# A change to a kernel

A Trainium2 kernel in raw Bass. Each change is traced through the code before it is run; then its result is given, and at the end why.

## The inputs

From the reference program:

~~~python
D_MODEL = 1024
BATCH = 1
SEQ = 512
DEPTH = 1
RET_HEADS = 4
RET_DK = 64
RET_DV = 128
RET_CHUNK = 128
DSA_HEADS = 8
DSA_KV_HEADS = 2
DSA_HD = 64
IDX_HEADS = 8
IDX_HD = 64
TOPK_MAX = 256
Q_BLOCK = 128
N_EXPERTS = 32
TOP_K = 4
D_EXPERT = D_MODEL
SWIGLU_LIMIT = 7.0
SWIGLU_ALPHA = 1.702
MOE_BLOCK = 128
EPS = 1e-6
RET_W = RET_HEADS * RET_DV
DSA_W = DSA_HEADS * DSA_HD
MIX_W = RET_W + DSA_W
IN_SPLITS = (RET_HEADS * RET_DK,
             RET_HEADS * RET_DK,
             RET_W,
             RET_W,
             DSA_HEADS * DSA_HD,
             DSA_KV_HEADS * DSA_HD,
             DSA_KV_HEADS * DSA_HD,
             IDX_HEADS * IDX_HD,
             IDX_HD,
             IDX_HEADS)
IN_COLS = sum(IN_SPLITS)
kernel_name = 'hybrid_retention_dsa_moe_layer'
_drawn_inputs = setup_inputs
def setup_inputs(seed: int = 0) -> dict:
    key = jax.random.key(seed)
    ks = jax.random.split(key, 16)
    f32 = jnp.float32
    def nrm(k, shape, scale):
        return jax.random.normal(k, shape, f32) * scale
    return {
        'x': nrm(ks[0], (BATCH, SEQ, D_MODEL), 1.0),
        'c': nrm(ks[1], (BATCH, D_MODEL), 1.0),
        'ada_w': nrm(ks[2], (DEPTH, D_MODEL, 6 * D_MODEL), 0.5 * D_MODEL ** -0.5),
        'ada_b': nrm(ks[3], (DEPTH, 6 * D_MODEL), 0.02),
        'norm1_g': 1.0 + nrm(ks[4], (DEPTH, D_MODEL), 0.02),
        'w_in': nrm(ks[5], (DEPTH, D_MODEL, IN_COLS), D_MODEL ** -0.5),
        'mix_scale': 1.0 + nrm(ks[6], (DEPTH, MIX_W), 0.02),
        'w_o': nrm(ks[7], (DEPTH, MIX_W, D_MODEL), MIX_W ** -0.5),
        'norm2_g': 1.0 + nrm(ks[8], (DEPTH, D_MODEL), 0.02),
        'router_w': nrm(ks[9], (DEPTH, D_MODEL, N_EXPERTS), D_MODEL ** -0.5),
        'router_b': nrm(ks[10], (DEPTH, N_EXPERTS), 0.01),
        'w_gu': nrm(ks[11], (DEPTH, N_EXPERTS, D_MODEL, 2 * D_EXPERT), D_MODEL ** -0.5),
        'b_gu': nrm(ks[12], (DEPTH, N_EXPERTS, 2 * D_EXPERT), 0.01),
        'w_down': nrm(ks[13], (DEPTH, N_EXPERTS, D_EXPERT, D_MODEL), D_EXPERT ** -0.5),
        'b_down': nrm(ks[14], (DEPTH, N_EXPERTS, D_MODEL), 0.01),
        'final_g': 1.0 + nrm(ks[15], (D_MODEL,), 0.02),
    }
def setup_inputs(seed=0):
    import zlib
    import numpy as np
    out = dict(_drawn_inputs(seed))
    spreads = {}
    factors = {'norm1_g': 3.105,
     'mix_scale': 6.937,
     'norm2_g': 11.527,
     'router_b': 21.462,
     'b_gu': 43.538,
     'b_down': 180.167,
     'final_g': 22.802}
    for name, (base, spread) in spreads.items():
        noise = np.random.default_rng([zlib.crc32(name.encode()), seed]).standard_normal(out[name].shape)
        drawn = base * np.exp(spread * noise) if base else spread * noise
        out[name] = __import__('jax').numpy.asarray(drawn.astype(out[name].dtype))
    for name, factor in factors.items():
        out[name] = (out[name] * factor).astype(out[name].dtype)
    return out
~~~

## The kernel

This version passes the check below. Parts that the changes do not touch are left out, as marked.

~~~python
import math
from contextlib import ExitStack
import numpy as np
import concourse.bass as bass
from concourse import mybir
ALU = mybir.AluOpType
ACT = mybir.ActivationFunctionType
AX = mybir.AxisListType
F32 = mybir.dt.float32
F32R = mybir.dt.float32r
BF16 = mybir.dt.bfloat16
I32 = mybir.dt.int32
U32 = mybir.dt.uint32
P = 128
D = 1024
S = 512
T = S // P
KD = D // P
# ... lines 19 to 23 left out
E = 32
K = 4
# ... lines 26 to 30 left out
OVER = (S * K) // (CAP + 1)
# ... lines 32 to 42 left out
GU, DN = 8, 4
CHUNKS = GU + DN
PARTS = 4
HALF = SLOT // 2
AHEAD = 4
# ... lines 48 to 67 left out
AFTER_MIX = [f"o{t}{q}" for t in range(T - 1) for q in range(2)] + ["l0", "o30", "c0", "l1", "o31"]
AFTER_MIX += ["c1", "l2", "l3", "c2", "c3"]
D_ = {name: D_WO + n for n, name in enumerate(AFTER_MIX)}
# ... lines 71 to 76 stand in the diff
H_DVE = 5
def build(nc, x, c, ada_w, ada_b, norm1_g, w_in, mix_scale, w_o, norm2_g, router_w, router_b,
          w_gu, b_gu, w_down, b_down, final_g, out):
    x = x.rearrange("b s d -> (b s) d")
    out = out.rearrange("b s d -> (b s) d")
    ada_w, w_in, w_o, router_w = ada_w[0], w_in[0], w_o[0], router_w[0]
    w_gu, b_gu, w_down, b_down = w_gu[0], b_gu[0], w_down[0], b_down[0]
    xn2_dram = nc.dram_tensor("xn2_rows", (S, D), F32, kind="Internal").ap()
# ... lines 85 to 91 stand in the diff
        def sb(name, shape, dt=F32):
            return ctx.enter_context(nc.sbuf_tensor(name, shape, dt))
        def sem(name):
            return ctx.enter_context(nc.semaphore(name))
        banks = ctx.enter_context(nc.psum_tensor("bank", [P, 4096], F32))
        bank = [banks[:, 512 * i:512 * i + 512] for i in range(8)]
        ring = sb("ring", [P, SLOTS * SLOT])
        xs = sb("xs", [P, T, D])
# ... lines 100 to 102 left out
        def view(at, *dims):
            n = int(np.prod(dims))
            assert at + n <= AREA, (at, dims)
            v = area[:, at:at + n]
            if len(dims) == 2:
                v = v.rearrange("p (a b) -> p a b", a=dims[0])
            if len(dims) == 3:
                v = v.rearrange("p (a b c) -> p a b c", a=dims[0], b=dims[1])
            return v
# ... lines 112 to 143 left out
        isq = view(11264, 2 * K, P)
        isl = view(12288, 2 * K, P)
# ... lines 146 to 150 left out
        uc = view(11264, D)
        ys = view(12288, D)
        sg = view(13312, D)
# ... lines 154 to 160 stand in the diff
        dist = sb("dist", [P, S])
        future = sb("future", [P, S])
        iota_p = dist[:, 0:P]
        after = dist[:, P:2 * P]
        vec_in = view(0, P)[0:72, :]
        eid = sb("eid", [P, 1])
        tok4 = sb("tok4", [P, T * K])
# ... lines 168 to 187 left out
        idxf = sb("idxf", [P, T * K])
        dgate = sb("dgate", [P, T, K])
        gates = sb("gates", [P, T, K])
        rank = sb("rank", [P, T * K])
        blk = sb("blk", [P, T * K])
        flag = sb("flag", [P, 1])
# ... lines 194 to 206 left out
        act_hi = nc.alloc_sbuf_tensor_at("act_hi", [P, KD, P], F32R, offset=tail_at + 4 * 5632)
        act_lo = nc.alloc_sbuf_tensor_at("act_lo", [P, KD, P], F32R, offset=tail_at + 4 * 6656)
        with ExitStack() as first:
# ... lines 210 to 224 stand in the diff
        aidx = future[:, 66:67].bitcast(U32)
        tabT = routes[:, 1280:1408]
        tab = routes[:, 1408:1536]
        dstf, empty = routes[:, 1536:1584], routes[:, 1584:1632]
        dst_i, tok_i = routes[:, 1632:1680].bitcast(I32), routes[:, 1680:1736].bitcast(I32)
# ... lines 230 to 234 left out
        hi_ready, lo_ready, chunk_used = sem("hi_ready"), sem("lo_ready"), sem("chunk_used")
# ... lines 236 to 269 left out
        first_ready, zeros_ready = sem("first_ready"), sem("zeros_ready")
        gate_diff, gate_exp = sem("gate_diff"), sem("gate_exp")
# ... lines 272 to 278 stand in the diff
        all_scattered = sem("all_scattered")
        last_rows_in = sem("last_rows_in")
        y_in = [sem(f"y_in{t}") for t in range(T)]
        gates_ready, gates_stored, gate_in = sem("gates_ready"), sem("gates_stored"), sem("gate_in")
# ... lines 283 to 320 left out
            def at(self, c):
                return self.n0 + c
# ... lines 323 to 327 left out
        class Later:
            def __init__(self, i):
                self.i = i
            def at(self, c):
                return self.i * CHUNKS + (c - DN)
# ... lines 333 to 337 left out
        def rows_of(t):
            rows = ring[:, t * K * D:(t + 1) * K * D] if t < T - 1 else ring_more[:]
            return rows.rearrange("p (k d) -> p k d", k=K)
        def half_cols(n):
            return slice((n % 2) * 512, (n % 2) * 512 + 512)
        block = ctx.enter_context(nc.Block())
        @block.sync
        def _(sp):
# ... lines 346 to 350 left out
            for t in range(T):
                sp.dma_start(xs[:, t, :], x[t * P:(t + 1) * P, :]).then_inc(x_in[t], 16)
# ... lines 353 to 407 left out
            def raw_free(period, c):
                sp.wait_ge(lo_ready, period.at(c) - (SLOTS - 1))
# ... lines 410 to 424 stand in the diff
                    if i > 0 or c >= SLOTS:
                        raw_free(period, c)
# ... lines 427 to 433 left out
            def steady(i, e, e_before):
                period = Later(i)
                for c in range(GU):
                    raw_free(period, c)
# ... lines 438 to 445 stand in the diff
            def closing(i, e_before):
                period = Later(i)
# ... lines 448 to 460 stand in the diff
            closing(E, E - 1)
            sp.wait_ge(tables_ready, 1)
            n_over = sp.value_load(over_i[0:1, 16:17], min_val=0, max_val=OVER)
            with sp.If(n_over > 0):
                e_first = sp.value_load(over_i[0:1, 0:1], min_val=0, max_val=E - 1)
                opening(E, e_first)
                with sp.Fori(E + 1, ITEMS) as i:
                    e = sp.value_load(over_i[0:1, bass.ds(i - E, 1)], min_val=0, max_val=E - 1)
                    e_before = sp.value_load(over_i[0:1, bass.ds(i - (E + 1), 1)], min_val=0, max_val=E - 1)
                    steady(i, e, e_before)
# ... lines 471 to 473 left out
            for t in range(T):
                sp.dma_start(xs[:, t, :], sum_dram[t * P:(t + 1) * P, :]).then_inc(y_in[t], 16)
            for n in range(2 * T):
                t, cols = n // 2, half_cols(n)
                sp.wait_ge(out_ready, n + 1)
                sp.dma_start(out[t * P:(t + 1) * P, cols], xs[:, t, cols]).then_inc(out_done, 16)
            sp.wait_ge(out_done, 16 * 2 * T)
        @block.gpsimd
        def _(pool):
            steps = [0]
            def done(ins):
                steps[0] += 1
                ins.then_inc(pool_step, 1)
                pool.wait_ge(pool_step, steps[0])
# ... lines 488 to 490 left out
            done(nc.gpsimd.affine_select(out=ident[:], in_=ones[:], compare_op=ALU.is_equal, fill=0.0, base=0,
# ... lines 492 to 496 left out
            done(nc.gpsimd.iota(tok4[:], pattern=[[P * K, T], [1, K]], base=1, channel_multiplier=K,
# ... lines 498 to 501 left out
            nc.gpsimd.memset(flag[0:32, :], 0.0).then_inc(consts_ready, 1)
# ... lines 503 to 524 left out
            nc.gpsimd.memset(flag[0:32, :], 0.0).then_inc(late_consts, 1)
# ... lines 526 to 531 left out
            pool.dma_start(g_row, g_dram[0].partition_broadcast(P)).then_inc(g1_in, 16)
            pool.wait_ge(act_taken, A_MIX + RH)
            pool.wait_ge(values_taken, 4)
# ... lines 535 to 549 stand in the diff
            pool.dma_start(fg_row, final_g.partition_broadcast(P)).then_inc(last_rows_in, 16)
            for t in range(T):
                pool.wait_ge(xn2_ready, t + 1)
                pool.dma_start(xn2_dram[t * P:(t + 1) * P, :], xn2[:, t, :]).then_inc(xn2_stored, 16)
                pool.wait_ge(x2_ready, 2 * t + 2)
                pool.dma_start(sum_dram[t * P:(t + 1) * P, :], xs[:, t, :]).then_inc(sum_stored, 16)
            pool.wait_ge(xn2_stored, 16 * T)
            last_token, last_row = pool.to_reg(S - 1), pool.to_reg(S * K - 1)
            def gather():
                pool.indirect_dma_start(out=xg, out_offset=None, in_=xn2_dram,
# ... lines 560 to 565 stand in the diff
                gather()
                pool.sem_clear(gidx_ready)
            pool.wait_ge(lists_ready, 1)
            take_rows(slice(1, 2))
# ... lines 570 to 573 left out
            def store(i, before):
# ... lines 575 to 580 left out
                pool.wait_ge(y_ready, i + 1)
# ... lines 582 to 585 left out
                pool.indirect_dma_start(out=sum_dram,
                                        out_offset=bass.IndirectOffsetOnAxis(ap=aidx[:, 0:1], axis=0),
                                        in_=ys, in_offset=None, bounds_check=last_token, oob_is_err=False,
                                        compute_op=ALU.add).then_inc(scattered, 16)
                pool.sem_clear(aidx_ready)
            def opening(i):
                bring(i, slice(i + 2, i + 3))
            def steady(i):
                if i is 1:
                    bring(1, slice(3, 4))
                    store(1, slice(0, 1))
# ... lines 597 to 600 left out
            def closing(i):
                store(i, slice(i - 1, i))
                pool.wait_ge(scattered, i * 16)
            opening(0)
            pool.wait_ge(gates_ready, 1)
            pool.dma_start(gate_dram.rearrange("(t p k) o -> p t (k o)", t=T, k=K), gates[:]).then_inc(gates_stored, 16)
# ... lines 607 to 620 left out
        def _(a):
            steps = [0]
            def done(ins):
                steps[0] += 1
                ins.then_inc(act_step, 1)
                a.wait_ge(act_step, steps[0])
            def copy(dst, src, scale=1.0):
                return nc.scalar.activation(dst, src, ACT.Copy, scale=scale)
# ... lines 629 to 632 left out
            for t in range(T):
                a.wait_ge(x_in[t], 16)
                done(nc.scalar.activation(xn[:, t, :], xs[:, t, :], ACT.Square, accum_out=ss[:, t:t + 1]))
            a.wait_ge(consts_ready, 1)
            copy(nmax[:, 0, 0:1], ident[:, 0:1]).then_inc(y_ready, 1)
            nc.scalar.activation(rt[:, 0:T], ss[:, 0:T], ACT.Sqrt, scale=1.0 / D, bias=epsc[:]).then_inc(rms_root, 1)
            a.wait_ge(rms_inv, 1)
            for t in range(T):
                copy(xn[:, t, :], xs[:, t, :], ri[:, t:t + 1]).then_inc(xn_ready, 1)
            j = A_VEC
            a.wait_ge(act_full, j + 1)
            copy(vecT[:], abank(j)[:, 0:72]).then_inc(act_taken, 1)
            def w_hi_part(h):
# ... lines 646 to 654 left out
                copy(split_half(w_hi, h), w_half(h)).then_inc(w_hi_ready, 1)
# ... lines 656 to 658 left out
            for k in range(KD):
# ... lines 660 to 663 left out
                else:
                    affine(h_whole[k], hbank(k)[:], a1[:, k:k + 1], modA[:, k:k + 1]).then_inc(act_taken, 1)
                    a.wait_ge(act_taken, j + 1)
                    copy(h_hi[:, k, :], h_whole[k]).then_inc(h_hi_ready, 1)
            for h in range(2, AHEAD):
                w_hi_part(h)
            def take(j, dst, scale=1.0, src=None):
                a.wait_ge(act_full, j + 1)
                copy(dst, abank(j)[:] if src is None else src, scale).then_inc(act_taken, 1)
# ... lines 673 to 701 left out
            def rows_out_of_bank(half):
                a.wait_ge(rest_used, KD * (half + 1))
                copy(mrow[:, half, :], bank[7][:]).then_inc(mrow_ready, 1)
# ... lines 705 to 728 left out
            for h in range(RH):
# ... lines 730 to 734 left out
                copy(ro[:, :, h, :], b[:].rearrange("p (t e) -> p t e", t=T)).then_inc(ro_taken, 1)
# ... lines 736 to 754 left out
            def values_out(half):
                a.wait_ge(values_full, 2 * half + 2)
                for n in range(2):
                    k = 4 + 2 * n + half
                    copy(hT[:, k, :], bank[6 + n][:], vecT[:, 64 + k:65 + k]).then_inc(values_taken, 1)
            def retention_out(k):
                j = A_MIX + k
                a.wait_ge(act_full, j + 1)
                copy(hT[:, k, :], abank(j)[:], vecT[:, 64 + k:65 + k]).then_inc(act_taken, 1)
# ... lines 764 to 775 left out
            def normal(t):
                a.wait_ge(x2_ready, 2 * t + 2)
                done(nc.scalar.activation(xn2[:, t, :], xs[:, t, :], ACT.Square, accum_out=ss[:, t:t + 1]))
# ... lines 779 to 781 left out
                copy(xn2[:, t, :], xs[:, t, :], ri[:, t:t + 1]).then_inc(xn2_ready, 1)
# ... lines 783 to 792 left out
            def hi(period, c):
                a.wait_ge(*period.landed(c))
                if period.i is not first or c >= PARTS:
                    a.wait_ge(chunk_used, period.at(c) - (PARTS - 1))
                copy(e_hi[:, c % PARTS, :], raw(period.raw_slot(c))).then_inc(hi_ready, 1)
# ... lines 798 to 800 left out
            hi(Opening(0), 0)
            hi(Opening(0), 1)
# ... lines 803 to 808 left out
            def x_parts(i):
                for half in range(2):
# ... lines 811 to 817 left out
                    copy(x_hi[:, 4 * half:4 * half + 4, :], xgT[:, 4 * half:4 * half + 4, :]).then_inc(xhi_ready, 1)
            def act_parts(i):
                for half in range(2):
                    a.wait_ge(at_full, i * 2 + (half - 1))
                    copy(act_hi[:, 4 * half:4 * half + 4, :],
                         bank[6 + half].rearrange("p (k n) -> p k n", k=4)).then_inc(ahi_ready, 1)
            def glu(i, full):
                a.wait_ge(chunk_used, full)
                nc.scalar.activation(sg, banks[:, 0:1024], ACT.Gelu_apprx_sigmoid).then_inc(glu_ready, 1)
            def opening(i):
                period, after = Opening(i), Later(i + 1)
                for c in range(PARTS, GU):
                    hi(period, c)
                glu(i, period.at(GU))
                x_parts(i + 1)
                for c in range(PARTS):
                    hi(after, c)
            def steady(i):
                period, after = Later(i), Later(i + 1)
                act_parts(i)
                for c in range(PARTS, CHUNKS):
                    hi(period, c)
                glu(i, period.at(GU))
                x_parts(i + 1)
                for c in range(PARTS):
                    hi(after, c)
            def closing(i):
                act_parts(i)
            for c in range(2, PARTS):
                hi(Opening(0), c)
            x_parts(0)
            a.wait_ge(gate_diff, 1)
            nc.scalar.activation(gates[:], dgate[:], ACT.Exp).then_inc(gate_exp, 1)
# ... lines 851 to 857 left out
            with a.If(n_over > 0):
                for c in range(PARTS):
                    hi(Opening(E), c)
                opening(E)
# ... lines 862 to 870 stand in the diff
        @block.tensor
        def _(pe):
# ... lines 873 to 884 left out
            pe.transpose(abank(A_VEC)[:, 0:72], vec_in, ident[0:72, 0:72]).then_inc(act_full, 1)
            def mod_rows(b, n, k, used):
                have(n)
                for g in range(4):
                    mm = pe.matmul(b[32 * g:32 * g + 32, :], sc_c[:, k:k + 1].broadcast_to((P, 32)),
# ... lines 890 to 898 left out
            def rest_turned(half):
# ... lines 900 to 902 left out
                for q in range(4):
                    mm = pe.transpose(abank(j)[:, q * P:(q + 1) * P], mrow[:, half, q * P:(q + 1) * P], ident[:])
# ... lines 905 to 910 left out
            for k in range(KD):
                if k == KD - 1:
                    for kk in range(KD // 2, KD):
                        mod_rows(bank[0], LOAD_A[kk], kk, ada_used)
                    pe.wait_ge(mrow_ready, 1)
                    for q in range(4):
                        mm = pe.transpose(bank[0][:, q * P:(q + 1) * P], mrow[:, 0, q * P:(q + 1) * P], ident[:])
                    mm.then_inc(mod_full, 1)
                    pe.wait_ge(h_copied, 1)
                for t in range(T):
                    mm = pe.transpose(hbank(k)[:, t * P:(t + 1) * P], xn[:, t, k * P:(k + 1) * P], ident[:])
# ... lines 922 to 945 left out
            for t in range(T):
                mm = pe.transpose(abank(A_IT)[:, t * IH:(t + 1) * IH], iwT[:, t * P:(t + 1) * P], ident[0:IH, 0:IH])
# ... lines 948 to 972 left out
            def by_token(o, h, t):
                pair, rows = slice(h % AHEAD, h % AHEAD + 2), slice(t * P, (t + 1) * P)
                for k in range(KD):
                    kk = slice(k * P, (k + 1) * P)
# ... lines 977 to 1168 left out
            def table_turned():
                pe.wait_ge(table_in, 1)
                pe.transpose(bank[5][:, 0:P], tabT, ident[:]).then_inc(table_full, 1)
            def table_summed():
                pe.wait_ge(table_in, 2)
                pe.matmul(bank[5][:, P:P + 1], after, flag[:], start=True, stop=True).then_inc(table_full, 1)
            def table_chosen():
# ... lines 1176 to 1178 left out
                pe.matmul(bank[4][0:1, 48:49], ones[:, 0:1], flag[:], start=True, stop=True).then_inc(table_full, 1)
# ... lines 1180 to 1188 left out
            def x_turn(i, half):
                for q in range(4):
                    k = 4 * half + q
                    mm = pe.transpose(bank[6 + half][:, q * P:(q + 1) * P], xg[:, k * P:(k + 1) * P], ident[:])
                mm.then_inc(xt_full, 1)
            def act_turn(i, half):
                pairs = act.rearrange("p (q f k) -> p q k f", q=DN, k=2)
                pe.wait_ge(xt_taken, i * 2 + (half + 1))
                for q in range(4):
                    mm = pe.transpose(bank[6 + half][:, q * P:(q + 1) * P], pairs[:, 2 * half + q // 2, q % 2, :],
                                      ident[:])
                mm.then_inc(at_full, 1)
            def gate_up(period):
                i = period.i
                pe.wait_ge(g_rows_in, i * 64 + 64)
# ... lines 1204 to 1207 left out
                for b in range(4):
                    rows = slice(32 * b, 32 * b + 3)
                    pe.matmul(bank[b][:], ones_b[rows, :], bias_g[rows, :], start=True, stop=False)
                for c in range(GU):
                    pe.wait_ge(lo_ready, period.at(c) + 1)
                    for b in range(4):
                        cols = slice(b * 512, b * 512 + 512)
                        hi, lo = e_hi[:, c % PARTS, cols], e_lo[c % PARTS][:, cols]
                        pe.matmul(bank[b][:], x_hi[:, c, :], hi, start=False, stop=False)
                        pe.matmul(bank[b][:], x_hi[:, c, :], lo, start=False, stop=False)
                        mm = pe.matmul(bank[b][:], x_lo[:, c, :], hi, start=False, stop=(c == GU - 1))
                    mm.then_inc(chunk_used, 1)
                    if i is 0:
# ... lines 1221 to 1230 stand in the diff
                    pe.wait_ge(lo_ready, period.at(c) + 1)
                    for k in range(2):
                        kk = 2 * n + k
# ... lines 1234 to 1240 stand in the diff
            def opening(i):
                gate_up(Opening(i))
                pe.wait_ge(gathered, i * 16 + 16)
# ... lines 1244 to 1271 left out
            with pe.If(n_over > 0):
                opening(E)
# ... lines 1274 to 1279 stand in the diff
            def done(ins):
                steps[0] += 1
                ins.then_inc(dve_step, 1)
                v.wait_ge(dve_step, steps[0])
            tt, ts, stt = nc.vector.tensor_tensor, nc.vector.tensor_scalar, nc.vector.scalar_tensor_tensor
            v.wait_ge(csig_ready, 1)
            tt(sc_c[:], cs[:], csig[:], ALU.mult).then_inc(silu_ready, 1)
            v.wait_ge(rms_root, 1)
            nc.vector.reciprocal(ri[:, 0:T], rt[:, 0:T]).then_inc(rms_inv, 1)
            def w_lo_part(h):
                v.wait_ge(w_hi_ready, h + 1)
                tt(split_half(w_lo, h), w_half(h), split_half(w_hi, h).bitcast(F32),
# ... lines 1292 to 1296 left out
            done(tt(modA[:].rearrange("p (g j) -> p g j", g=4),
                    bank[0].rearrange("p (j g r) -> p g j r", j=4, r=32)[:, :, :, 0],
                    vecT[:, 0:16].rearrange("p (g j) -> p g j", g=4), ALU.add))
            stt(out=a1[:], in0=modA[:, 8:16], scalar=1.0, in1=vecT[:, 48:56], op0=ALU.add,
                op1=ALU.mult).then_inc(affine_ready, 1)
            v.wait_ge(affine_ready, 1)
            w_lo_part(0)
            for k in range(KD):
                if k == 2:
                    w_lo_part(1)
                if k < H_DVE:
                    v.wait_ge(act_taken, A_HT + k + 1)
                    ts(h_whole[k], hbank(k)[:], a1[:, k:k + 1], modA[:, k:k + 1], ALU.mult,
                       ALU.add).then_inc(h_copied, 1)
# ... lines 1311 to 1313 left out
                tt(h_lo[:, k, :], h_whole[k], h_hi[:, k, :].bitcast(F32), ALU.subtract).then_inc(h_lo_ready, 1)
            for h in range(2, 10):
                w_lo_part(h)
            for n in range(3 * IH):
# ... lines 1318 to 1321 left out
                stt(out=o, in0=rel[:, n % 3, 0:w], scalar=iw[:, t, h:h + 1],
                    in1=future[:, S - w:S] if h == 0 else o, op0=ALU.mult, op1=ALU.add).then_inc(rel_added, 1)
                v.wait_ge(rel_added, n + 1)
            def lo(period, c):
                v.wait_ge(hi_ready, period.at(c) + 1)
                tt(e_lo[c % PARTS][:], raw(period.raw_slot(c)), e_hi[:, c % PARTS, :].bitcast(F32),
                   ALU.subtract).then_inc(lo_ready, 1)
            def x_rest(i):
                for half in range(2):
                    v.wait_ge(xhi_ready, i * 2 + (half + 1))
                    at = slice(4 * half, 4 * half + 4)
                    tt(x_lo[:, at, :], xgT[:, at, :], x_hi[:, at, :].bitcast(F32), ALU.subtract).then_inc(xlo_ready, 1)
            def act_rest(i):
                for half in range(2):
                    v.wait_ge(ahi_ready, i * 2 + (half - 1))
                    at = slice(4 * half, 4 * half + 4)
                    tt(act_lo[:, at, :], bank[6 + half].rearrange("p (k n) -> p k n", k=4),
                       act_hi[:, at, :].bitcast(F32), ALU.subtract).then_inc(alo_ready, 1)
            for t in range(1, T):
# ... lines 1341 to 1353 left out
                done(ts(work[:, 0:w], work[:, 0:w], -2.0e38, UNSEEN, ALU.is_ge, ALU.mult))
                done(tt(neg[:, NEG_AT[t]:NEG_AT[t] + w], work[:, 0:w], dist[:, S - w:S], ALU.add))
            done(ts(work[:, 0:P], future[:, 384:512], 0.0, UNSEEN, ALU.is_lt, ALU.mult))
            done(tt(neg[:, 0:P], work[:, 0:P], dist[:, 384:512], ALU.add))
            for t in range(T):
                v.wait_ge(rgsig_ready, t + 1)
                tt(rgs[:, t, :], dbank(D_RG + t)[:], rsig[:, t, :], ALU.mult).then_inc(dve_taken, 1)
            def gate_rows():
                v.wait_ge(g_bias_in, 64)
                v.wait_ge(mrow_ready, 3)
                for half in range(2):
                    at = slice(64 * half, 64 * half + 64)
                    tt(g_vals[at, :], mrow[at, half, :], g_vals[at, :], ALU.add).then_inc(g_ready, 1)
            v.wait_ge(decay_ready, RH)
            for h in range(RH):
# ... lines 1369 to 1372 left out
                for m in range(T):
                    j = D_RS + h * T + m
                    v.wait_ge(dve_full, j + 1)
                    tt(rs[:, h % 2, RS_AT[m]:RS_AT[m] + RS_W[m]], dbank(j)[:, 0:RS_W[m]],
                       decay[:, h, 0:RS_W[m]], ALU.mult).then_inc(dve_taken, 1)
# ... lines 1378 to 1389 left out
            def normalised(i):
# ... lines 1391 to 1394 left out
                for b in range(2):
                    p = pr[:, i % 4, b, 0:w]
                    ts(p, p, pinv[:, i % 4, b:b + 1], None, ALU.mult).then_inc(norm_ready, 1)
            v.wait_ge(act_taken, A_M1 + 1)
            done(tt(modB[:], modB[:], vecT[:, 24:40], ALU.add))
            stt(out=a2[:], in0=modB[:, 8:16], scalar=1.0, in1=vecT[:, 56:64], op0=ALU.add,
                op1=ALU.mult).then_inc(affine_ready, 1)
            v.wait_ge(g_stored, 64)
            v.wait_ge(ro_full, RH)
            for i in range(STEPS + TURN_LAG):
# ... lines 1405 to 1409 left out
                for r in range(2 * (i - RET_FROM), 2 * (i - RET_FROM) + 2):
                    if 0 <= r < T * RH:
                        o = rgs[:, r // RH, (r % RH) * P:(r % RH + 1) * P]
                        stt(out=o, in0=ro[:, r // RH, r % RH, :], scalar=ri[:, r:r + 1], in1=o,
                            op0=ALU.mult, op1=ALU.mult).then_inc(ret_ready, 1)
# ... lines 1415 to 1417 left out
            def residual(t, q):
                j = D_[f"o{t}{q}"]
                o = xs[:, t, q * 512:(q + 1) * 512]
                v.wait_ge(dve_full, j + 1)
                tt(tmp, dbank(j)[:], g_row[:, q * 512:(q + 1) * 512], ALU.mult).then_inc(dve_taken, 1)
                v.wait_ge(dve_taken, j + 1)
                tt(o, o, tmp, ALU.add).then_inc(x2_ready, 1)
# ... lines 1425 to 1428 left out
            def choose(t):
                j = D_[f"l{t}"]
                v.wait_ge(dve_full, j + 1)
                tt(lgt[:, t, :], dbank(j)[:, 0:E], rb[:], ALU.add).then_inc(dve_taken, 1)
# ... lines 1433 to 1435 left out
                done(nc.vector.tensor_copy(idxf[:, t * K:(t + 1) * K], idx8[:, t, 0:K]))
                o = hot[:, t * K:(t + 1) * K, :]
                done(tt(o, iota_p[:, 0:E].unsqueeze(1).broadcast_to((P, K, E)),
                        idxf[:, t * K:(t + 1) * K].unsqueeze(2).broadcast_to((P, K, E)), ALU.is_equal))
                nc.vector.tensor_reduce(hot32[:, t, :], o.rearrange("p k e -> p e k"), AX.X,
                                        ALU.add).then_inc(hot_ready, 1)
            def place(t):
                c4 = slice(t * K, (t + 1) * K)
                j = D_[f"c{t}"]
                v.wait_ge(dve_full, j + 1)
                tt(hotC, hot[:, c4, :], dbank(j)[:, 0:E].unsqueeze(1).broadcast_to((P, K, E)),
                   ALU.mult).then_inc(dve_taken, 1)
                v.wait_ge(dve_taken, j + 1)
                done(nc.vector.tensor_reduce(rank[:, c4], hotC, AX.X, ALU.add))
                done(ts(blk[:, c4], rank[:, c4], float(CAP), None, ALU.is_ge))
                for b in range(2, BLOCKS):
                    done(stt(out=blk[:, c4], in0=rank[:, c4], scalar=float(CAP * b), in1=blk[:, c4], op0=ALU.is_ge,
                             op1=ALU.add))
                done(stt(out=rank[:, c4], in0=blk[:, c4], scalar=-float(CAP), in1=rank[:, c4], op0=ALU.mult,
                         op1=ALU.add))
                done(stt(out=blk[:, c4], in0=blk[:, c4], scalar=float(E), in1=idxf[:, c4], op0=ALU.mult,
                         op1=ALU.add))
                if t >= 2:
                    v.wait_ge(places_used, t - 1)
                at = (t % 2) * K
                tt(isq[:, at:at + K, :], iota_p.unsqueeze(1).broadcast_to((P, K, P)),
                   blk[:, c4].unsqueeze(2).broadcast_to((P, K, P)), ALU.is_equal)
                for k in range(K):
                    n = t * K + k
                    last = ts(isl[:, at + k, :], iota_p, rank[:, n:n + 1], tok4[:, n:n + 1], ALU.is_equal, ALU.mult)
                last.then_inc(places_ready, 1)
            def first_places(t):
                done(nc.vector.tensor_copy(first_rank[:, t:t + 1], dbank(D_[f"c{t}"])[:, 0:1]))
                ts(first_slots[:, t, :], iota_p, first_rank[:, t:t + 1], hot32[:, t, 0:1], ALU.is_equal,
                   ALU.mult).then_inc(first_ready, 1)
# ... lines 1471 to 1476 left out
            v.wait_ge(late_consts, 1)
            residual(2, 0)
# ... lines 1479 to 1485 stand in the diff
            first_places(0)
            place(0)
# ... lines 1488 to 1501 left out
            tt(dgate[:], top8[:, :, 0:K], top8[:, :, 0:1].broadcast_to((P, T, K)), ALU.subtract).then_inc(gate_diff, 1)
# ... lines 1503 to 1510 left out
            def lists(at, end):
                r = slice(at, end)
                done(ts(empty[:, r], dstf[:, r], 0.0, float(8 * S), ALU.is_equal, ALU.mult))
                done(stt(out=dstf[:, r], in0=dstf[:, r], scalar=-1.0, in1=empty[:, r], op0=ALU.add, op1=ALU.add))
# ... lines 1515 to 1522 left out
            done(nc.vector.tensor_reduce(pos[:], tab, AX.X, ALU.max))
            done(ts(flag[:], pos[:], 0.0, None, ALU.is_gt))
            nc.vector.memset(flag[0:E, :], 0.0).then_inc(table_in, 1)
# ... lines 1526 to 1528 left out
            ts(sel16[:], iota_p[:, 0:16], pos[:, 0:1], flag[:, 0:1], ALU.is_equal, ALU.mult).then_inc(table_in, 1)
            lo(Opening(0), 7)
            v.wait_ge(gate_exp, 1)
# ... lines 1532 to 1537 stand in the diff
            lists(E, 48).then_inc(tables_ready, 1)
            v.wait_ge(last_rows_in, 32)
            def clip(i, full):
                v.wait_ge(chunk_used, full)
                ts(uc, banks[:, 1024:2048], LIMIT + 1.0, 1.0 - LIMIT, ALU.min, ALU.max).then_inc(up_ready, 1)
            def swiglu(i):
                v.wait_ge(up_ready, i + 1)
                v.wait_ge(glu_ready, i + 1)
                stt(out=act, in0=sg, scalar=GLU_TOP, in1=uc, op0=ALU.min, op1=ALU.mult).then_inc(act_ready, 1)
            def rows_out(i, full):
                v.wait_ge(chunk_used, full)
# ... lines 1549 to 1551 left out
                stt(out=ys, in0=banks[:, 2048:3072], scalar=gate, in1=g2_row, op0=ALU.mult,
                    op1=ALU.mult).then_inc(y_ready, 1)
# ... lines 1554 to 1573 left out
                for c in range(PARTS):
                    lo(after, c)
                rows_out(i, i * CHUNKS + 8)
# ... lines 1577 to 1582 stand in the diff
                steady(i)
            closing(E)
            n_over = v.value_load(over_i[0:1, 16:17], min_val=0, max_val=OVER)
# ... lines 1586 to 1592 left out
            def final(t):
                v.wait_ge(last_root, t + 1)
                done(nc.vector.reciprocal(ri[:, t:t + 1], rt[:, t:t + 1]))
                for n in (2 * t, 2 * t + 1):
# ... lines 1597 to 1603 stand in the diff
_OUTS = [((1, S, D), "float32")]
def kernel(**inputs):
    import concourse.bacc as bacc
# ... lines 1607 to 1609 left out
    for name in _INS:
        a = np.ascontiguousarray(inputs[name])
        arrays[f"in_{name}"] = a
        args.append(nc.dram_tensor(f"in_{name}", a.shape, mybir.dt.from_np(a.dtype), kind="ExternalInput").ap())
    for i, (shape, dtype) in enumerate(_OUTS):
        args.append(nc.dram_tensor(f"out_{i}", shape, mybir.dt.from_np(np.dtype(dtype)),
                                   kind="ExternalOutput").ap())
# ... lines 1617 to 1619 left out
~~~

## The check

Each version is built for the chip and then run in the instruction-level simulator with its race detector on. The run must end, and the outputs must be finite and agree with the reference within bounds. A version can fail by a data race, a semaphore race, a deadlock, NaN or inf, wrong values, a read of memory that it has not written, or a refusal by the build. The simulator fills memory that was never written with NaN and refuses most reads of bytes that still belong to an earlier tile.

## Change 1, to the kernel above

~~~diff
--- before.py
+++ after.py
@@ -71,6 +71,7 @@
 W_HALVES = 24
 PAIRS = [(q, 4 + (q ^ 1)) for q in range(4)]
 STEPS = 4 * T
+BIAS_BANKS = [0, 2, 6, 4]
 TURN_LAG, VALUE_LAG = 3, 5
 RET_FROM = 5
 SPLIT_EVERY = 3
@@ -85,7 +86,6 @@
     g_dram = nc.dram_tensor("g_rows", (2, D), F32, kind="Internal").ap()
     sum_dram = nc.dram_tensor("sum_rows", (S, D), F32, kind="Internal").ap()
     bias_g_dram = nc.dram_tensor("bias_g_parts", (4, E, 3, 512), BF16, kind="Internal").ap()
-    bias_d_dram = nc.dram_tensor("bias_d_parts", (4, E, 3, 256), BF16, kind="Internal").ap()
     gate_dram = nc.dram_tensor("gate_rows", (S * K, 1), F32, kind="Internal").ap()
     ctx = ExitStack()
     with ctx:
@@ -154,7 +154,9 @@
         act = view(17408, D)
         g2_row = view(9216, D)
         fg_row = view(10240, D)
-        bias_g, bias_d = view(14336, 256).bitcast(BF16), view(14592, 512).bitcast(BF16)
+        bias_g = view(14336, 256).bitcast(BF16)
+        b_down_cols = view(14592, 256)
+        gate_t = view(13312, T, P)
         ones_b = view(15104, P // 2).bitcast(BF16)
         ident = sb("ident", [P, P])
         ones = sb("ones", [P, P])
@@ -210,15 +212,18 @@
             h_lo = first.enter_context(nc.sbuf_tensor("h_lo", [P, KD, S], F32R))
             h_hi = first.enter_context(nc.sbuf_tensor("h_hi", [P, KD, S], F32R))
         ring_more = sb("ring_more", [P, 2 * SLOT])
-        b_raw = ring_more[:, 0:768]
-        b_part = ring_more[:, 768:768 + 3 * 384].bitcast(BF16).rearrange("p (j n) -> p j n", j=3)
+        b_raw = ring_more[:, 0:512]
+        b_part = ring_more[:, 768:768 + 3 * 256].bitcast(BF16).rearrange("p (j n) -> p j n", j=3)
         with ExitStack() as second:
             hT = second.enter_context(nc.sbuf_tensor("hT", [P, KD, S], F32))
             ro = hT[:, 0:4, :].rearrange("p t (h e) -> p t h e", h=RH)
         x_hi = sb("x_hi", [P, KD, P], F32R)
         x_lo = sb("x_lo", [P, KD, P], F32R)
         routes = sb("routes", [P, 1736])
+        hot_rows = routes[:, 0:512]
         hot = routes[:, 0:512].rearrange("p (n e) -> p n e", e=E)
+        gate_of = routes[:, 640:768].rearrange("p (t e) -> p t e", e=E)
+        gate_4 = routes[:, 0:512].rearrange("p (t g e) -> p t g e", t=T, g=4)
         hotC = routes[:, 512:640].rearrange("p (n e) -> p n e", e=E)
         hot32 = routes[:, 1024:1152].rearrange("p (t e) -> p t e", e=E)
         gate = future[:, 65:66]
@@ -272,7 +277,10 @@
         tables_ready, bias_in, bias_stored = sem("tables_ready"), sem("bias_in"), sem("bias_stored")
         gidx_ready, gathered = sem("gidx_ready"), sem("gathered")
         sidx_ready, scattered = sem("sidx_ready"), sem("scattered")
-        g_rows_in, d_rows_in = sem("g_rows_in"), sem("d_rows_in")
+        g_rows_in = sem("g_rows_in")
+        b_down_in, b_down_ready, gate_4_ready = sem("b_down_in"), sem("b_down_ready"), sem("gate_4_ready")
+        rows_left, gate_t_full, gate_t_ready = sem("rows_left"), sem("gate_t_full"), sem("gate_t_ready")
+        bias_sum_full, bias_added = sem("bias_sum_full"), sem("bias_added")
         xt_full, xt_taken, at_full = sem("xt_full"), sem("xt_taken"), sem("at_full")
         ahi_ready, alo_ready = sem("ahi_ready"), sem("alo_ready")
         up_ready, glu_ready, act_ready, y_ready = sem("up_ready"), sem("glu_ready"), sem("act_ready"), sem("y_ready")
@@ -410,15 +418,12 @@
             def up_bias(e):
                 for g in range(4):
                     sp.dma_start(bias_g[32 * g:32 * g + 3, :], bias_g_dram[g, e, :, :]).then_inc(g_rows_in, 16)
-            def down_bias(e):
-                for g in range(4):
-                    sp.dma_start(bias_d[0:3, 256 * g:256 * g + 256], bias_d_dram[g, e, :, :]).then_inc(d_rows_in, 16)
             def opening(i, e):
                 period = Opening(i)
                 for c in range(GU):
                     if c == 6:
                         if i == 0:
-                            sp.wait_ge(bias_stored, 32)
+                            sp.wait_ge(bias_stored, 16)
                         else:
                             sp.wait_ge(chunk_used, period.at(0) - (CHUNKS - 1))
                         up_bias(e)
@@ -438,8 +443,6 @@
                     gu_chunk(period, c, e)
                     if c == 4:
                         up_bias(e)
-                    if c == 6:
-                        down_bias(e_before)
                 for q in range(DN):
                     raw_free(period, GU + q)
                     down_chunk(period, GU + q, q, e_before)
@@ -448,13 +451,10 @@
                 for q in range(DN):
                     raw_free(period, q)
                     down_chunk(period, q, q, e_before)
-                sp.wait_ge(chunk_used, period.at(0) - (DN - 1))
-                down_bias(e_before)
             sp.wait_ge(act_taken, A_RV + 2 * T)
             for g in range(4):
                 rows = slice(32 * g, 32 * g + 32)
                 sp.dma_start(b_raw[rows, 0:512], b_gu[:, 512 * g:512 * g + 512]).then_inc(bias_in, 16)
-                sp.dma_start(b_raw[rows, 512:768], b_down[:, 256 * g:256 * g + 256]).then_inc(bias_in, 16)
             opening(0, 0)
             with sp.Fori(1, E) as i:
                 steady(i, i, i - 1)
@@ -535,15 +535,16 @@
             pool.dma_start(rw, router_w.rearrange("(k p) e -> p k e", p=P)).then_inc(router_in, 16)
             pool.dma_start(rb[:], router_b[0].partition_broadcast(P)).then_inc(router_in, 16)
             done(nc.gpsimd.memset(ones_b, 1.0))
-            done(nc.gpsimd.memset(bias_d, 0.0))
-            pool.wait_ge(bias_in, 16 * 8)
-            done(nc.gpsimd.tensor_scalar(b_raw[64:128, 0:512], b_raw[64:128, 0:512], 1.0, None, ALU.add))
+            for g in range(4):
+                pool.dma_start(b_down_cols[32 * g:32 * g + 32, :],
+                               b_down[:, 256 * g:256 * g + 256]).then_inc(b_down_in, 16)
+            pool.wait_ge(bias_in, 16 * 4)
+            done(nc.gpsimd.tensor_scalar(b_raw[64:128, :], b_raw[64:128, :], 1.0, None, ALU.add))
             for j in range(3):
                 done(nc.gpsimd.tensor_copy(b_part[:, j, :], b_raw))
                 if j < 2:
                     done(nc.gpsimd.tensor_tensor(b_raw, b_raw, b_part[:, j, :], ALU.subtract))
-            pool.dma_start(bias_g_dram.rearrange("g e j n -> (g e) j n"), b_part[:, :, 0:512]).then_inc(bias_stored, 16)
-            pool.dma_start(bias_d_dram.rearrange("g e j n -> (g e) j n"), b_part[:, :, 512:768]).then_inc(bias_stored, 16)
+            pool.dma_start(bias_g_dram.rearrange("g e j n -> (g e) j n"), b_part).then_inc(bias_stored, 16)
             done(nc.gpsimd.memset(xg, 0.0))
             nc.gpsimd.memset(zeros, 0.0).then_inc(zeros_ready, 1)
             pool.dma_start(g2_row, g_dram[1].partition_broadcast(P)).then_inc(last_rows_in, 16)
@@ -560,6 +561,13 @@
                                         in_offset=bass.IndirectOffsetOnAxis(ap=gidx[:, 0:1], axis=0),
                                         bounds_check=last_token, oob_is_err=False).then_inc(gathered, 16)
             done(nc.gpsimd.memset(tok_i[:, 48:56], 0))
+            pool.wait_ge(b_down_in, 64)
+            pool.wait_ge(last_rows_in, 32)
+            for g in range(4):
+                rows = slice(32 * g, 32 * g + 32)
+                nc.gpsimd.tensor_tensor(b_down_cols[rows, :], b_down_cols[rows, :], g2_row[rows, 256 * g:256 * g + 256],
+                                        ALU.mult).then_inc(b_down_ready, 1)
+                pool.wait_ge(b_down_ready, g + 1)
             def take_rows(nxt):
                 pool.tensor_copy(gidx[:].bitcast(I32), tok_i[:, nxt]).then_inc(gidx_ready, 1)
                 pool.wait_ge(gidx_ready, 1)
@@ -862,9 +870,11 @@
                 with a.Fori(E + 1, ITEMS) as i:
                     steady(i)
                 closing(ITEMS)
+            a.wait_ge(gate_t_full, 1)
+            copy(gate_t, bank[6].rearrange("p (t n) -> p t n", t=T)).then_inc(gate_t_ready, 1)
             nc.scalar.activation(nmax[:, 0, 0:1], epsc[:], ACT.Sqrt)
             for t in range(T):
-                a.wait_ge(y_in[t], 16)
+                a.wait_ge(bias_added, t + 1)
                 done(nc.scalar.activation(rows_of(t)[:, 1, :], xs[:, t, :], ACT.Square, accum_out=ss[:, t:t + 1]))
                 nc.scalar.activation(rt[:, t:t + 1], ss[:, t:t + 1], ACT.Sqrt, scale=1.0 / D,
                                      bias=epsc[:]).then_inc(last_root, 1)
@@ -1221,10 +1231,7 @@
                         beside_first(c)
             def down(period, c0):
                 i = period.i
-                pe.wait_ge(d_rows_in, i * 64)
                 pe.wait_ge(y_ready, i)
-                for q in range(2):
-                    pe.matmul(bank[4 + q][:], ones_b, bias_d[:, q * 512:q * 512 + 512], start=True, stop=False)
                 pe.wait_ge(alo_ready, i * 2)
                 for n in range(DN):
                     c = c0 + n
@@ -1234,7 +1241,7 @@
                         for q in range(2):
                             cols = slice(k * D + q * 512, k * D + q * 512 + 512)
                             hi, lo = e_hi[:, c % PARTS, cols], e_lo[c % PARTS][:, cols]
-                            pe.matmul(bank[4 + q][:], act_hi[:, kk, :], hi, start=False, stop=False)
+                            pe.matmul(bank[4 + q][:], act_hi[:, kk, :], hi, start=(kk == 0), stop=False)
                             pe.matmul(bank[4 + q][:], act_hi[:, kk, :], lo, start=False, stop=False)
                             mm = pe.matmul(bank[4 + q][:], act_lo[:, kk, :], hi, start=False, stop=(kk == KD - 1))
                     mm.then_inc(chunk_used, 1)
@@ -1274,6 +1281,25 @@
                 with pe.Fori(E + 1, ITEMS) as i:
                     steady(i)
                 closing(ITEMS)
+            pe.wait_ge(gate_4_ready, 1)
+            for t in range(T):
+                mm = pe.transpose(bank[6][:, t * P:(t + 1) * P], hot_rows[:, t * P:(t + 1) * P], ident[:])
+            mm.then_inc(gate_t_full, 1)
+            pe.wait_ge(gate_t_ready, 1)
+            pe.wait_ge(b_down_ready, 4)
+            def bias_sums(t, groups):
+                for g in groups:
+                    rows, b = slice(32 * g, 32 * g + 32), BIAS_BANKS[t] + g // 2
+                    mm = pe.matmul(bank[b][:, (g % 2) * 256:(g % 2) * 256 + 256], gate_t[rows, t, :],
+                                   b_down_cols[rows, :], start=True, stop=True)
+                return mm
+            bias_sums(0, (0, 2))
+            bias_sums(1, (1, 3))
+            bias_sums(0, (1, 3)).then_inc(bias_sum_full, 1)
+            bias_sums(1, (0, 2)).then_inc(bias_sum_full, 1)
+            bias_sums(2, (0, 2, 1, 3)).then_inc(bias_sum_full, 1)
+            pe.wait_ge(rows_left, 1)
+            bias_sums(3, (0, 2, 1, 3)).then_inc(bias_sum_full, 1)
         @block.vector
         def _(v):
             steps = [0]
@@ -1479,7 +1505,7 @@
             residual(2, 1)
             choose(0)
             inverse(2)
-            v.wait_ge(bias_stored, 32)
+            v.wait_ge(bias_stored, 16)
             lo(Opening(0), 0)
             residual(3, 0)
             v.wait_ge(dve_full, D_["c0"] + 1)
@@ -1532,6 +1558,14 @@
             done(nc.vector.tensor_reduce(ss[:, 0:T], gates[:], AX.X, ALU.add))
             done(nc.vector.reciprocal(ri[:, 0:T], ss[:, 0:T]))
             tt(gates[:], gates[:], ri[:, 0:T].unsqueeze(2).broadcast_to((P, T, K)), ALU.mult).then_inc(gates_ready, 1)
+            v.wait_ge(gates_ready, 1)
+            done(tt(hot, hot, gates.rearrange("p t k -> p (t k)").unsqueeze(2).broadcast_to((P, T * K, E)), ALU.mult))
+            for t in range(T):
+                done(nc.vector.tensor_reduce(gate_of[:, t, :], hot[:, t * K:(t + 1) * K, :].rearrange("p k e -> p e k"),
+                                             AX.X, ALU.add))
+            for t in range(T):
+                o = nc.vector.tensor_copy(gate_4[:, t, :, :], gate_of[:, t, :].unsqueeze(1).broadcast_to((P, 4, E)))
+            o.then_inc(gate_4_ready, 1)
             v.wait_ge(table_full, 3)
             done(nc.vector.tensor_copy(dstf[:, E:48], bank[4][:, 0:16]))
             done(nc.vector.tensor_copy(over_i[:], bank[4][0:1, 32:49]))
@@ -1577,6 +1611,7 @@
             def closing(i):
                 act_rest(i)
                 rows_out(i, i * CHUNKS)
+                v.wait_ge(y_ready, i + 1)
             opening(0)
             steady(1)
             with v.Fori(2, E) as i:
@@ -1597,7 +1632,17 @@
                     o = xs[:, t, half_cols(n)]
                     stt(out=o, in0=o, scalar=ri[:, t:t + 1], in1=fg_row[:, half_cols(n)], op0=ALU.mult,
                         op1=ALU.mult).then_inc(out_ready, 1)
+            def add_bias(t):
+                v.wait_ge(y_in[t], 16)
+                v.wait_ge(bias_sum_full, t + 1)
+                at = 512 * BIAS_BANKS[t]
+                tt(xs[:, t, :], xs[:, t, :], banks[:, at:at + 1024], ALU.add).then_inc(bias_added, 1)
+            nc.vector.memset(flag[:], 0.0).then_inc(rows_left, 1)
+            add_bias(0)
             for t in range(T):
+                if t + 1 < T:
+                    add_bias(t + 1)
+                v.wait_ge(bias_added, t + 1)
                 final(t)
 _INS = ["x", "c", "ada_w", "ada_b", "norm1_g", "w_in", "mix_scale", "w_o", "norm2_g", "router_w",
         "router_b", "w_gu", "b_gu", "w_down", "b_down", "final_g"]
~~~

### Trace

1. Hunks in order.
- `BIAS_BANKS = [0, 2, 6, 4]` names a PSUM bank pair per token tile.
- `bias_d_dram` goes.
- Views: `bias_d` goes. `b_down_cols` takes columns 14592–14848 and `gate_t` takes 13312–13824.
- `b_raw` shrinks to 512 columns and `b_part` to 3 x 512 bf16. `hot_rows`, `gate_of` (640:768) and `gate_4` (0:512) are views of `routes`.
- Semaphores: `d_rows_in` goes and eight are added.
- SP: `down_bias` and its calls go, `bias_stored` is awaited at 16, and four DMAs feed `bias_in`.
- Pool: four `b_down` loads, one bias store, and `b_down_cols` multiplied by `g2_row`.
- ACT: copies bank 6 to `gate_t`; the last norm waits on `bias_added`.
- PE: the bias matmul of `down` goes and `start=(kk == 0)` comes in; transposes and `bias_sums` are added at the end.
- DVE: a gate table is built, `closing` gains a `y_ready` wait, and `add_bias` is added.

2. Does the smaller bias split hold together? `b_part` has 768 fp32 columns, which is 1536 bf16, equal to 3 x 512. Its end at column 1536 lies at the old middle of the tile, and `b_raw` ends at 512. The store of [128,3,512] matches `(g e) j n` of (4,32,3,512). `bias_in` receives 4 x 16 = 64 and Pool waits for `16 * 4`. `bias_stored` receives 16, and both waiters ask for 16. Rows 64–127 still get the added 1.0. The counts close.

3. Removed waits. `d_rows_in` was awaited only in `down`, and that line goes with its producers. The SP `chunk_used` wait in `closing` protected only the load of `bias_d`. PE keeps `pe.wait_ge(y_ready, i)` before banks 4 and 5 are written. Without the bias matmul, the first write to each bank is the `hi` product with kk = 0, whose flag is true for q = 0 and q = 1 separately. For kk = 7 the last product carries stop. The Trainium skill's PSUM page says the first matmul of a group must clear the bits, and this one does.

4. `b_down_cols`: DMAs g = 0..3 fill rows 32g..32g+31, all 128, with columns 256g..256g+255 of `b_down`. They stand where Pool formerly cleared `bias_d` over the same columns, after the same printed waits, `act_taken` and `values_taken`. All four increments are needed for `b_down_in` 64, so no partial count passes. `last_rows_in` 32 needs both row loads, each queued earlier on Pool. Each product then reads and writes equal partitions in SBUF, and PE waits for `b_down_ready` 4. These steps wait only on DMAs and on Pool's own products, so no cycle forms.

5. Gate table. `hot` is [P,16,32]; `gates` flattened is [P,16], broadcast to 32. The `gates_ready` wait covers the same-engine read. The product is completed by `done`, each of four reductions is completed, and then `gate_4` overwrites `hot`. For t, `gate_4` spans columns 128t..128t+127, and every reduction of `hot` is already finished. The last copy increments `gate_4_ready`; DVE is strict FIFO, so copies 0–2 precede it. Whether the bytes of columns 640:768 have other users, and those of 0:512 a later one, is not traced here. `gates.rearrange` is called on the tensor itself where neighbouring lines write `gates[:]`; whether the handle has the method is not shown by printed lines.

6. End of PE. Bank 6 is transposed into after `closing`. Its earlier readers are ACT (`ahi_ready`) and DVE (`alo_ready`); the last `down` waits `alo_ready` at 2E, and DVE waits ahi first, so both reads are done. Transposed row 32g+e holds the gate of expert e, one copy per g. ACT copies bank 6 to `gate_t` after `gate_t_full`. `gate_t` lies within `sg`. Could `swiglu` still read it? PE's last `down` depends through `alo_ready`, `ahi_ready` and `at_full` on transposing `act`, which `swiglu` writes, so that read is over. ACT's own `glu` writes are over by the same chain: `swiglu` waits for `glu_ready`, PE waits for `act_ready`, and ACT's copy waits for `gate_t_full`.

7. Bias sums. For t = 0, g = 0 and 1 fill halves of bank 0, and g = 2 and 3 halves of bank 1: 1024 columns in order. Each matmul is a whole group with K = 32, M = 128, N = 256, both operands starting at partition 32g. A second start in a bank clears bits, not data, and nothing accumulates afterwards.

8. Can two row tiles write one bank together? The order is g0→0, g2→1, g1→2, g3→3, g1→0, g3→1, g0→2, g2→3. The second write to bank 0 is in row tile 1, behind that tile's own write to bank 2, issued after g0→0. For t = 2 the order is g0→6, g2→7, g1→6, g3→7, with one instruction between writers of bank 6 in different row tiles. The Trainium skill's tensor page says different row groups may overlap, and its PSUM page says such writers of one bank collide. On silicon this spacing is weak; t = 3 repeats it on banks 4 and 5. MATMULs start and end in program order by the same pages, but overlap is not excluded. Whether the simulator counts two matmuls of one in-order queue as a conflict is not shown. This stays open as a risk for B.

9. Banks against other engines. Banks 0–3 were read by `glu` and `clip`; `swiglu` waits for both, and the last `act_turn` comes after it. Bank 7 has the same `alo_ready` closure as bank 6. Bank 6 is rewritten for t = 2 only after `gate_t_ready`. Banks 4 and 5 are read by `rows_out`: `y_ready` starts with one from ACT, and `rows_out` for 1..E brings E+1, which `closing(E)` awaits before the memset that raises `rows_left`. The overflow branch closes likewise with ITEMS. `flag` was last read by PE before `table_full` 3, already awaited by DVE.

10. Finish. DVE runs `add_bias(0)`, `add_bias(1)`, `final(0)`, `add_bias(2)`, `final(1)`, `add_bias(3)`, `final(2)`, `final(3)`. `bias_sum_full` reaches 1, 2, 3, 4 in tile order, banks 0, 2, 6, 4 giving starts 0, 1024, 3072, 2048. `tt` has one PSUM input and spans 1024 columns inside 4096. ACT's square waits `bias_added` t+1 and the `Sqrt` after it raises `last_root`, which `final(t)` awaits before overwriting `xs`. `add_bias(t+1)` needs `y_in` and PE only, never ACT's later roots, so there is no cycle. PE's t = 3 needs `rows_left`, issued before `add_bias(0)`.

11. Values. Formerly each chosen expert added gate x g2 x (product + b_down). Now the scatter adds gate x g2 x product, and the sum over 32 experts of gate x (b_down x g2) is added once per token. Unchosen experts have gate 0 from the one-hot product. fp32 operands replace a three-part bf16 split, so precision does not fall.

12. Weighing: the counts, lifetimes and algebra all close. The riskiest new access is the PE writing banks 4 and 5 for t = 3, closed against DVE by `pe.wait_ge(rows_left, 1)` after the `y_ready` wait. Remaining risks are the row tiles of step 8 first, then unseen tenants of `routes` and the handle's method in step 5. A pass is forecast.

Verdict before the run: it passes the check (chance of passing: 68 in 100).

### Result

The version failed with a data race.

~~~text
PsumBankConflict: PSUM bank conflict (core 0): PE WRITE(bank) and the earlier PE WRITE(bank) both use PSUM bank 0, partitions 0-31, and nothing orders them: the earlier instruction is PE instruction #6603 and engine PE is only synchronized with PE instructions through #6602. PSUM collision: two Tensor Engine matmuls from different row tiles (stationary operands at SBUF partitions 0 and 32, tiling mode 32x128) write the same PSUM bank quadrant (partitions 0-127 and 0-127) without ordering. The PE array runs different row tiles of one tiling mode concurrently; on trn2 this is NRT error 1004 (PSUM_COLLISION) at 4 or more fp32 columns per matmul and silently wrong sums at 1-2 columns.
Prior Instruction I-4349 :  PE Matmult wait:S[b_down_ready]>=4 out=[dt.float32@bank_set:[[4096, 128], [1, 256]]] in=[dt.float32@area_set+14592:[[18440, 32], [1, 256]], dt.float32@area_set+13312:[[18440, 32], [1, 128]]] start_tensor_calc=True stop_tensor_calc=True tile_size=(32, 128) tile_position=(0, 0) 
Current Instruction I-4353 :  PE Matmult out=[dt.float32@bank_set+256:[[4096, 128], [1, 256]]] in=[dt.float32@area_set+604672:[[18440, 32], [1, 256]], dt.float32@area_set+603392:[[18440, 32], [1, 128]]] start_tensor_calc=True stop_tensor_calc=True tile_size=(32, 128) tile_position=(32, 0) 
~~~

## Trying a fix

Step 8 found this: `bias_sums(0, (0, 2))`, then `bias_sums(0, (1, 3))`. The prior write, I-4349 (#6603), is g = 0 at tile position (0, 0); the current I-4353 is g = 1 at (32, 0), `bank_set+256`. Order exists only through #6602. Tiles 2 and 3 repeat it.

~~~diff
--- before.py
+++ after.py
@@ -1294,11 +1294,10 @@
                                    b_down_cols[rows, :], start=True, stop=True)
                 return mm
-            bias_sums(0, (0, 2))
-            bias_sums(1, (1, 3))
-            bias_sums(0, (1, 3)).then_inc(bias_sum_full, 1)
-            bias_sums(1, (0, 2)).then_inc(bias_sum_full, 1)
-            bias_sums(2, (0, 2, 1, 3)).then_inc(bias_sum_full, 1)
-            pe.wait_ge(rows_left, 1)
-            bias_sums(3, (0, 2, 1, 3)).then_inc(bias_sum_full, 1)
+            for t in range(T):
+                if t == T - 1:
+                    pe.wait_ge(rows_left, 1)
+                bias_sums(t, (0, 2)).then_inc(bias_sum_full, 1)
+                pe.wait_ge(bias_sum_full, 2 * t + 1)
+                bias_sums(t, (1, 3)).then_inc(bias_sum_full, 1)
         @block.vector
         def _(v):
@@ -1635,5 +1634,5 @@
             def add_bias(t):
                 v.wait_ge(y_in[t], 16)
-                v.wait_ge(bias_sum_full, t + 1)
+                v.wait_ge(bias_sum_full, 2 * t + 2)
                 at = 512 * BIAS_BANKS[t]
                 tt(xs[:, t, :], xs[:, t, :], banks[:, at:at + 1024], ALU.add).then_inc(bias_added, 1)
~~~

Each half now writes two different banks, and the PE wait at 2t + 1 puts g = 0 and g = 2 before g = 1 and g = 3. Matmuls complete in order, so the increment on g = 2 covers g = 0. DVE waits at 2t + 2, up to the final count 8, and `rows_left` is raised before any `add_bias`, so no cycle forms. The remaining risk is a later fault that the collision hid, such as a left-out tenant or wrong values. Chance of passing: 85 in 100.

The patched version passed the check.

The run confirms that the wait at `2 * t + 1` closes the reported conflict, and that no further fault shows in the check; the patched version was not run on a chip. The patch cures the fault. It gives up the interleaving of tiles 0 and 1, while g = 0 and g = 2 of one half may still overlap. Tile 1 had the same slip on banks 2 and 3; the loop mends it too.

## Why change 1 failed

The Trainium skill's PSUM page decides the case: different row tiles may not write one bank at the same time, and software must synchronise them. Disjoint columns do not separate them. Before the change, `gate_up` gave row tile b only `bank[b]`, and the bias matmul of `down` used all 128 rows.

A chip could be harmed too: that page measured error 1004 when two row tiles write one bank and quadrant at once (not run for this kernel). The reported pair is perhaps spaced by row tile 1's own matmul into bank 2. Tile 3 has only g2→5 between g0→4 and g1→4, and the tensor page gives start gaps of about 4 ns between row tiles.

The trace in hindsight. Step 8 reached the exact place: it listed the order, named "one instruction between writers of bank 6 in different row tiles", and cited both the overlap and the collision. It then left the matter open because "Whether the simulator counts two matmuls of one in-order queue as a conflict is not shown". That question was not the deciding one. The printed `bias_sums` calls have no wait between two row tiles of one bank, and program order alone does not prevent overlap, as the step itself said. Distance in instructions was weighed as if it could stand for an order.

Step 12's claim that "the counts, lifetimes and algebra all close" is not what failed, since the patched version changes only the order of the bias sums and the waits and counts that go with it. Step 12 is false where it calls the PE writing banks 4 and 5 for t = 3 "the riskiest new access" on the ground of the DVE reads: the access that failed was the second row tile entering bank 0, which step 8 had left open. Its forecast of a pass was wrong for the same reason.

Step 2 calls column 1536 of `b_part` the "old middle of the tile", which no printed line supports; it is merely below the old end, 768 + 3 * 384 = 1920.

Step 5's doubt about `gates.rearrange` did not stop the build.

To carry over. When a change cuts matmul operands at 32-partition offsets, list row tile against PSUM bank for every matmul. Two row tiles of one tiling mode that write one bank and quadrant need a completion wait or an explicit drain between their writes, even on disjoint columns and with matmuls into other banks in between.
